# A change to a kernel

A Trainium2 kernel in Tile. Each change is traced through the code before it is run; then its result is given, and at the end why.

## The inputs

From the reference program:

~~~python
D_MODEL = 1024
BATCH = 1
SEQ = 256
DEPTH = 1
MEM_LEN = 256
HEAD_DIM = 64
MIX_WIDTH = D_MODEL
DA_WIDTH = MIX_WIDTH // 2
SB_WIDTH = MIX_WIDTH - DA_WIDTH
DA_HEADS = DA_WIDTH // (2 * HEAD_DIM)
DA_V = 2 * HEAD_DIM
SB_HEADS = SB_WIDTH // HEAD_DIM
DA_Q_COLS = DA_HEADS * 2 * HEAD_DIM
DA_K_COLS = DA_HEADS * 2 * HEAD_DIM
DA_V_COLS = DA_HEADS * DA_V
SB_COLS = SB_HEADS * HEAD_DIM
IN_COLS = DA_Q_COLS + DA_K_COLS + DA_V_COLS + 3 * SB_COLS
ROT_DIM = HEAD_DIM // 4
ROPE_THETA = 500000.0
X_HEADS = 4
X_HEAD_DIM = D_MODEL // X_HEADS
D_FF = 4 * D_MODEL
Q_BLOCK = 128
EPS = 1e-6
CHUNK = 64
MLA_HEADS = 8
MLA_Q_RANK = 384
MLA_KV_RANK = 256
MLA_NOPE = 64
MLA_ROPE = 32
MLA_V = 64
MLA_QK = MLA_NOPE + MLA_ROPE
ROPE_THETA_2 = 10000.0
RWKV_HEADS = 8
RWKV_HEAD = 64
RWKV_DIM = RWKV_HEADS * RWKV_HEAD
W_LORA = 64
A_LORA = 64
G_LORA = 128
LN_X_EPS = 64e-5
MIX_WIDTH_2 = MLA_HEADS * MLA_V + RWKV_DIM
MLA_COLS = MLA_Q_RANK + MLA_KV_RANK + MLA_ROPE
PEER_HEADS = 8
def setup_inputs(seed=0):
    out = dict(first_inputs(seed))
    for name, value in second_inputs(seed + 1).items():
        if name != "x":
            out[name + "_2"] = value
    return out
def setup_inputs(seed=0):
    import zlib
    import numpy as np
    out = dict(_drawn_inputs(seed))
    spreads = {}
    factors = {'g_subln': 2.806,
     'g_cross': 7.766,
     'g_mem': 6.357,
     'g_cq_2': 5.359,
     'g_qnorm_2': 5.255,
     'g_knorm_2': 5.545,
     'g_attn_out_2': 24.994,
     'ln_x_w_2': 51.645,
     'ln_x_b_2': 55.638,
     'g_ffn_2': 18.121,
     'r_k_2': 3.914}
    for name, (base, spread) in spreads.items():
        noise = np.random.default_rng([zlib.crc32(name.encode()), seed]).standard_normal(out[name].shape)
        drawn = base * np.exp(spread * noise) if base else spread * noise
        out[name] = __import__('jax').numpy.asarray(drawn.astype(out[name].dtype))
    for name, factor in factors.items():
        out[name] = (out[name] * factor).astype(out[name].dtype)
    return out
~~~

## The kernel

This version passes the check below. Parts that the changes do not touch are left out, as marked.

~~~python
import math
from contextlib import ExitStack
import numpy as np
import concourse.bass as bass
import concourse.tile as tile
from concourse import mybir
F32 = mybir.dt.float32
F32R = mybir.dt.float32r
BF = mybir.dt.bfloat16
F16 = mybir.dt.float16
I32 = mybir.dt.int32
U32 = mybir.dt.uint32
AF = mybir.ActivationFunctionType
OP = mybir.AluOpType
AX = mybir.AxisListType
PSUM = bass.MemoryType.PSUM
P = 128
T = 256
D = 1024
KC = D // P
EPS = 1e-6
NEG = -1e30
GS = 2.0 ** 15
CB = 5 * P
TAIL_CUT = (1,)
CUTS_O = (6, 8)
FIRST = (8, 9, 10, 0, 4, 1, 5)
PER_D = 1
PER_S = 2
U_LAST = 8
XV_EARLY = 1
# ... lines 32 to 38 stand in the diff
MEM_AFTER = 3
MEM_IN = (11, 12, 13, 14, 15, 6, 7, 3)
PLAN = ((8, 0, 0, 0), (9, 0, 0, 0), (16, 0, 0, 0), (17, 0, 0, 0), (0, 0, 0, 0), (1, 0, 0, 0), (2, 0, 0, 0), (3, 0, 0, 0), (4, 0, 0, 0), (5, 0, 2, 0))
W2_PRIO = 1
LN_SET = "natural_log_exp_and_others"
RAW_BUFS = 3
HI_BUFS = 3
LO_BUFS = 2
U_STEPS = 3
GATE_PRIO = 300
ATT_BUFS = 2
LIN_PS = 4
AHEAD_A = 2
AHEAD_X = 1
# ... lines 53 to 62 left out
def _cols(v, width=None):
    v = np.asarray(v).reshape(-1)
    if v.size % P:
        v = np.concatenate([v, np.zeros(P - v.size % P, v.dtype)])
    return np.ascontiguousarray(v.reshape(-1, P).T)
def _stat(w):
    k, n = w.shape
    return np.ascontiguousarray(
        w.reshape(k // P, P, n // P, P).transpose(2, 1, 0, 3).reshape(n // P, P, k))
def _mov(w):
    k, n = w.shape
    return np.ascontiguousarray(
        w.reshape(k // 256, 2, P, n // 512, 512).transpose(3, 0, 2, 1, 4).reshape(n // 512, k // 256, P, 1024))
def _actT(x):
    t, d = x.shape
    return np.ascontiguousarray(x.T.reshape(d // P, P, t).transpose(1, 0, 2))
def _head(v):
    z = np.zeros(v.shape[:-1] + (16,), v.dtype)
    return np.concatenate([v[..., :80], z, v[..., 80:], z], axis=-1)
PV_LAYOUT = {}
def _pv(inputs):
    g = lambda n: np.asarray(inputs[n]).reshape(-1)
    items = [("g_mix", g("g_mix")), ("g_cross", g("g_cross")), ("g_mem", g("g_mem")), ("g_mlp", g("g_mlp")),
# ... lines 86 to 90 left out
    cols, at = [], 0
    for n, v in items:
        c = _cols(v)
        PV_LAYOUT[n] = (at, at + c.shape[1])
        at += c.shape[1]
        cols.append(c)
    return np.ascontiguousarray(np.concatenate(cols, axis=1))
CL = {}
def _consts():
    f = np.float32
    items = []
    i = np.arange(P)
    items.append(("ident", np.eye(P, dtype=f)))
    items.append(("ntri", -(i[:, None] >= i[None, :]).astype(f)))
    items.append(("nones", -np.ones((P, P), f)))
# ... lines 106 to 117 stand in the diff
    f1 = np.float32(500000.0) ** (-np.arange(0, 16, 2, dtype=f) / f(16))
    f2 = np.float32(10000.0) ** (-np.arange(16, dtype=f) / f(16))
    for b in (0, 64):
        inv[b:b + 8, 0] = -f1
        inv[b + 32:b + 40, 0] = f1
    inv[64:80, 1] = f2
    inv[96:112, 1] = -f2
    inv[:, 2] = i % 64 < 32
    inv[:, 3] = -(i % 64 >= 32).astype(f)
    items.append(("inv", inv))
    at, cols = 0, []
    for n, v in items:
        CL[n] = (at, at + v.shape[1])
        at += v.shape[1]
        cols.append(v)
    return np.ascontiguousarray(np.concatenate(cols, axis=1))
def prep(inputs):
    I = {k: np.asarray(v) for k, v in inputs.items()}
# ... lines 136 to 138 left out
    A["pos"] = np.ascontiguousarray(np.stack([I["positions"][0], I["positions_2"][0]]))
    A["pv"] = _pv(I)
    A["lam"] = np.ascontiguousarray(np.stack(
# ... lines 142 to 144 left out
    turn = (np.arange(0, 1024, 64)[:, None] + np.r_[0:8, 16:40, 8:16, 40:64]).reshape(-1)
    A["w_in_s"] = _stat(np.concatenate([w[:, 0:1024][:, turn], w[:, 1536:2560]], axis=1))
    A["w_in_m"] = _mov(np.concatenate([w[:, 1024:1536], w[:, 2560:3072]], axis=1))
# ... lines 148 to 155 left out
    z = lambda n: np.zeros((D, n), np.float32)
    A["w_in2"] = _stat(np.concatenate([w[:, :640], _head(np.concatenate([z(64), w[:, 640:672]], axis=1)), w[:, 672:]], axis=1))
    w = I["w_uq_2"][0]
    A["w_uq"] = np.ascontiguousarray(_head(w.reshape(3, P, 8, 96)).transpose(1, 2, 0, 3).reshape(P, 3, 1024).transpose(1, 0, 2))
    w = I["w_uk_2"][0]
    A["w_uk"] = np.ascontiguousarray(w.reshape(2, P, 8, 64).transpose(1, 2, 0, 3).reshape(P, 1024))
    w = I["w_uv_2"][0]
    A["w_uv"] = np.ascontiguousarray(w.reshape(2, P, 512).transpose(1, 0, 2).reshape(P, 1024))
    A["lora"] = np.ascontiguousarray(np.concatenate(
        [np.concatenate([I["w2_2"][0], I["a2_2"][0]], axis=0), I["g2_2"][0]], axis=1))
    A["w_o"] = _stat(I["w_o_2"][0])
    A["w_pq"] = _stat(I["w_pq_2"][0])
    A["keys"] = np.ascontiguousarray(I["sub_keys_2"][0].transpose(3, 0, 1, 2).reshape(P, 16 * P))
    u = I["expert_u_2"][0]
    A["eu"] = np.ascontiguousarray(u.reshape(P, P, KC, P).transpose(1, 3, 2, 0).reshape(P, P, D))
    A["ev"] = np.ascontiguousarray(I["expert_v_2"][0].reshape(P, P, D))
    return A
_pv({n: np.zeros(s, np.float32) for n, s in dict(
    g_mix=D, g_cross=D, g_mem=D, g_mlp=D, g_final=D, g_mix_2=D, g_ffn_2=D, g_subln=128, g_cq_2=384, g_ckv_2=256,
    g_attn_out_2=512, rwkv_mu_2=1792, w0_2=512, a0_2=512, k_k_2=512, k_a_2=512, r_k_2=512, ln_x_w_2=512,
    ln_x_b_2=512, g_qnorm_2=96, g_knorm_2=96).items()})
# ... lines 177 to 179 left out
def body(tc, A, out):
    nc = tc.nc
    V, S, G, PE = nc.vector, nc.scalar, nc.gpsimd, nc.tensor
    es = ExitStack()
    with es:
        const = es.enter_context(tc.tile_pool(name="const", bufs=1))
        wp = es.enter_context(tc.tile_pool(name="wp", bufs=1))
        psw = es.enter_context(tc.tile_pool(name="ps", bufs=1, space=PSUM))
# ... lines 188 to 192 left out
        def plin():
            return psw.tile([P, 512], F32, tag="lin", name=nm("lin"), bufs=LIN_PS)
        def pw(g=None):
            if g is None:
                turn[0] ^= 1
            return psw.tile([P, 512], F32, tag=f"w{turn[0] if g is None else g}", name=nm("w"), bufs=4 - LIN_PS // 2)
# ... lines 199 to 216 left out
        es.enter_context(tc.tile_pool(name="line", bufs=1, side="right")).tile([P, 24], F32, name="line")
# ... lines 218 to 228 left out
        st = s1.enter_context(tc.tile_pool(name="st1", bufs=1))
        ident, ones = (const.tile([P, P], F32, name=n) for n in ("ident", "ones"))
        cst1 = st.tile([P, CB - P], F32, name="cst1")
        cst = early.tile([P, CL["inv"][0] - CB], F32, name="cst")
# ... lines 233 to 236 left out
        inv = const.tile([P, 4], F32, name="inv")
# ... lines 238 to 244 left out
        def C(n):
            a, b = CL[n]
            if a < CB:
                return cst1[:, a - P:b - P]
            return cst[:, a - CB:b - CB]
        def pvc(n, j=0):
            a, _ = PV_LAYOUT[n]
# ... lines 252 to 287 left out
        def sweeps3(ps, ks, wh, wl, x, start, stop, wide=False):
# ... lines 289 to 298 left out
        def act_split(dst, src, j, scale=None):
# ... lines 300 to 324 left out
        def xslot(name, slot, shape):
            both = xpools[slot].tile([P, 2] + shape, F32, tag=f"x{slot}", name=nm(name))
            return [both[:, i] for i in range(2)]
# ... lines 328 to 340 left out
        def lin_part(ps, x, w, k, nb, c0, c1, first=True, wide=False):
# ... lines 342 to 412 left out
        def rsq(dst, ss, n, eps=EPS, newton=None, tag="n", light=False, am=None):
# ... lines 414 to 426 left out
        def sumsq(pool, src, j, k, ps, mat=None, scale=None, bufs=2, pool_engine=False):
            q = pool.tile([P, T], F32, tag="sq" if bufs == 2 else "sq0", name=nm("sq"), bufs=bufs)
# ... lines 429 to 441 left out
                q = self.acc if self.n == 0 and not last else self.pool.tile([P, T], F32, tag="sq", name=nm("sq"), bufs=2)
# ... lines 443 to 527 left out
        V.tensor_scalar(rb8, rb, 0.125, None, op0=OP.mult)
# ... lines 529 to 577 left out
        at = s2.enter_context(tc.tile_pool(name="att", bufs=ATT_BUFS, reuse_waits="tile"))
# ... lines 579 to 585 left out
        def diff_head(h):
            sc_ = [pw(), pw()]
            for q in range(2):
                for c in range(2):
                    cs = slice(c * 64, c * 64 + 64)
# ... lines 591 to 625 left out
            sq = at.tile([P, T], F32, tag="sq", name=nm("sq"))
# ... lines 627 to 634 left out
        def stick_pair(j):
            zs, sps = [], []
            for i in range(2):
                rs = slice(i * 64, i * 64 + 64)
# ... lines 639 to 677 left out
        def chain(fn, ns):
            for n in ns:
                yield from fn(n)
# ... lines 681 to 708 left out
        mix(chain(stick_pair, range(4)), [wk(nb) for nb in range(8)] + [lambda n=n: lin_tok(ms, A["w_xv"], [n], evv) for n in range(XV_EARLY)], PER_S)
# ... lines 710 to 714 left out
        st = s3.enter_context(tc.tile_pool(name="st3", bufs=1))
# ... lines 716 to 724 left out
                    t_ = self.pool.tile([P, T], F32, tag="rt", name=nm("rt"), bufs=2)
# ... lines 726 to 737 left out
        s4 = ExitStack()
        at = s4.enter_context(tc.tile_pool(name="xatt", bufs=2))
        xo = xpair("xo", 1)
        def xhead(h):
            pT = [at.tile([P, 2, T], F32R, tag="xpT" + p, name=nm("xpT"), bufs=4) for p in "hl"]
            for q in range(2):
                s_ = pw()
# ... lines 745 to 794 left out
        ml = s5.enter_context(tc.tile_pool(name="mlp", bufs=1))
# ... lines 796 to 798 left out
        a_ = Pair(ml.tile([P, 32, 2, T], F32R, name="a"))
        def evup(nb, u):
            sq = ml.tile([P, T], F32, tag="usq", name=nm("usq"), bufs=2)
            V.scalar_tensor_tensor(sq, u, 0.0, u, op0=OP.max, op1=OP.mult)
            act_split(a_, sq, nb)
        lin_T(xs2, A["w_up"], KC, range(32), evup, wide=ml)
# ... lines 805 to 810 left out
        ss5 = SumSq(ml, KC, "5")
        class Res2(Res):
            def __call__(self, nb, ps):
                super().__call__(nb, ps)
                hg = ml.tile([P, T], F32, tag="hg", name=nm("hg"), bufs=2)
                S.activation(hg, xt[:, nb], AF.Copy, scale=pvc("g_final", nb))
                nc.sync.dma_start(spill[:, nb], hg)
                ss5.add(hg)
        res = Res2(ml, xs5, lambda j: gg[:, j:j + 1], mul=rl2)
        lin_T(a_, A["w_down"], 32, range(8), res, wide=ml)
        m5 = ml.tile([P, T], F32, name="m5")
        ss4 = res.sq.ps(True)
# ... lines 823 to 825 left out
        last = rsq(r5, m5, D, eps=0.0, newton=ml)
        r4 = early.tile([P, T], F32, name="r4")
        rsq(r4, ss4[:, :T], D, newton=ml)
        s5.close()
        s6 = ExitStack()
        ml = s6.enter_context(tc.tile_pool(name="mla", bufs=2, side="right", reuse_waits="tile"))
        st = s6.enter_context(tc.tile_pool(name="st6", bufs=1, reuse_waits="tile"))
        R, K = xt[:, 0:4], xt[:, 4:8]
        Vc = st.tile([P, 4, T], F32, name="Vc")
        kro = ml.tile([P, T], F32, name="kro", bufs=1)
        wag = st.tile([P, 2, T], F32, name="wag")
        wa, gl = wag[:, 0], wag[:, 1]
        lora = st.tile([P, 1024], F32, tag="KR", name="lora", bufs=2)
# ... lines 839 to 841 left out
        ssk = [SumSq(ml, 3), None]
        rk2 = ml.tile([P, T], F32, name="rk2", bufs=1)
        ecol = ml.tile([P, 4], F32, name="ecol", bufs=1)
        def ev2(nb, ps):
            if nb < 5:
                c = ml.tile([P, T], F32, tag="prd", name=nm("cq"))
                V.tensor_tensor(c, ps, r5, op=OP.mult)
                i, dst, g = (nb, cqp, "g_cq") if nb < 3 else (nb - 3, ckp, "g_ckv")
                act_split(dst, c, i, pvc(g, i))
                i = nb // 3
                ssk[i].add(c)
                if nb == 2:
                    p_ = ssk[0].col()
                    for i in range(2):
                        V.tensor_scalar(ecol[:, 2 * i:2 * i + 2], p_[:, 0:2], EPS / 384, EPS * EPS, op0=OP.mult, op1=OP.add)
                    ssk[1] = SumSq(ml, 2)
                elif nb == 4:
                    rsq(rk2, ssk[1].ps(True)[:, :T], 256, newton=ml, tag="n96")
            elif nb == 5:
                V.tensor_tensor(kro[64:], ps[64:], r5[64:], op=OP.mult)
            else:
                b = nb - 6
                pr = ml.tile([P, T + 1], F32, tag="pr", name=nm("pr"))
                G.memset(pr[:, 0:1], 0.0)
                V.tensor_tensor(pr[:, 1:], ps, r5, op=OP.mult)
                d = ml.tile([P, T], F32, tag="prd", name=nm("prd"))
                G.tensor_tensor(d, pr[:, :T], pr[:, 1:], op=OP.subtract)
# ... lines 869 to 874 stand in the diff
            G.memset(rst[:, 64 * c:64 * c + 1], 0.0)
        sa_, ia_ = CL["sT"][0] - CB, CL["iT"][1] - CB
        m2 = cst[:, sa_:ia_].rearrange("p (a t) -> p a t", a=2)
        idb = ident[:, None].to_broadcast([P, 4, P])
        f3 = lambda p: p.rearrange("p (h t) -> p h t", h=4)
        par = lambda h: slice((h % 2) * 64, (h % 2) * 64 + 64)
        def gates():
            S.activation(wa[0:64], wa[0:64], AF.Tanh)
            S.activation(gl, gl, AF.Sigmoid)
        gt = [st.tile([P, 2, T], F32, name="gt0"), wag]
        def gate_out(g):
            for j in (2 * g, 2 * g + 1):
                p_ = pw(g)
                PE.matmul(p_[:, :T], lhsT=lora[:, 512 + j * P:512 + j * P + P], rhs=gl, start=True, stop=True)
                S.activation(gt[j // 2][:, j % 2], p_[:, :T], AF.Copy)
        blk_in = [nc.dram_tensor(f"blk_in{g}", (8, 8, 16, 16), F32, kind="Internal").ap() for g in range(2)]
        blk_out = [nc.dram_tensor(f"blk_out{g}", (8, 2, 8, 16, 16), F32, kind="Internal").ap() for g in range(2)]
        def rwkv(g):
            gs = slice(2 * g, 2 * g + 2)
            t4 = lambda tag: st.tile([P, 2, 2, T], F32, name=f"{tag}{g}")
            fl = lambda a: a.rearrange("p a t -> p (a t)")
            p21 = st.tile([P, 4, 2, T], F32, name=f"p21{g}")
            p1, p2, p3 = p21[:, 2:4], p21[:, 0:2], t4("p3")
            sw, Ls, sa, kk, ksq, Lam = p1[:, 0], p1[:, 1], p2[:, 0], p2[:, 1], p3[:, 0], p3[:, 1]
            for i in range(2):
                j = 2 * g + i
                js = slice(j * P, j * P + P)
                for dst, rs, b in ((sw, slice(0, 64), "w0"), (sa, slice(64, 128), "a0")):
                    p_ = pw(g)
                    PE.matmul(p_[:, :T], lhsT=lora[rs, js], rhs=wa[rs], start=True, stop=True)
                    S.activation(dst[:, i], p_[:, :T], AF.Sigmoid, bias=pvc(b, j))
            yield
            for i in range(2):
                V.tensor_tensor_scan(Ls[:, i], rst, sw[:, i], 0.0, op0=OP.mult, op1=OP.add)
            V.tensor_tensor(sw, Ls, sw, op=OP.subtract)
            S.activation(sw, sw, AF.Exp, scale=-CDEC)
            S.activation(Lam, Ls, AF.Exp, scale=-CDEC)
            S.activation(Ls, Ls, AF.Exp, scale=CDEC)
            yield
            for i in range(2):
                j = 2 * g + i
                V.tensor_scalar(kk[:, i], K[:, j], pvc("k_k", j), None, op0=OP.mult)
                S.activation(ksq[:, i], K[:, j], AF.Square, scale=pvc("k_k", j))
            p_ = pw(g)
            PE.matmul(p_, lhsT=bones, rhs=ksq, start=True, stop=True)
            V.tensor_scalar(fl(ksq), p_, 1e-24, None, op0=OP.max)
            S.activation(ksq, ksq, AF.Ln, scale=2.0 ** 20)
            S.activation(ksq, ksq, AF.Exp, scale=-0.5, bias=LN20)
            V.tensor_tensor(kk, kk, ksq, op=OP.mult)
            yield
            kr = st.tile([P, 2, 2, T], F32, name=f"kr{g}")
            V.tensor_tensor(kr[:, :, 0], sw, kk, op=OP.mult)
            V.tensor_tensor(kr[:, :, 1], Lam, R[:, gs], op=OP.mult)
# ... lines 928 to 930 left out
            G.tensor_tensor(kk, kk, Ls, op=OP.mult)
            kp = sa
            for i in range(2):
                j = 2 * g + i
                V.tensor_scalar(kp[:, i], sa[:, i], 1.0, pvc("k_a", j), op0=OP.subtract, op1=OP.mult)
                V.scalar_tensor_tensor(kp[:, i], kp[:, i], 1.0, K[:, j], op0=OP.add, op1=OP.mult)
                V.scalar_tensor_tensor(R[:, j], R[:, j], pvc("r_k", j), kp[:, i], op0=OP.mult, op1=OP.mult)
            G.tensor_tensor(kp, kp, Ls, op=OP.mult)
            beta, khat = kk, kp
            yield
            KR = st.tile([P, 2, 4, 2, 64], F32, tag="KR", name=nm("KR"), bufs=2)
            tk = st.tile([P, 3, 2, 256], F32, name=f"tk{g}")
            for i, src in enumerate((Vc[:, gs], kr[:, :, 0], beta, khat)):
                p_ = pw(g)
                for t in range(2):
                    for jj in range(2):
                        o_ = (2 * t + jj) * P
                        if i:
                            PE.transpose(p_[:, o_:o_ + P], src[:, jj, t * P:t * P + P], ident)
                        else:
                            PE.matmul(p_[:, o_:o_ + P], lhsT=src[:, jj, t * P:t * P + P], rhs=C("cent"), start=o_ == 0,
                                      stop=o_ == 3 * P, skip_group_check=True)
                if i == 1:
                    S.activation(KR[:, :, :, 0], p_.rearrange("p (t h d) -> p t h d", t=2, h=4), AF.Copy)
                else:
                    S.activation(tk[:, (i + 2) % 4], p_.rearrange("p (t c) -> p t c", t=2), AF.Copy)
# ... lines 957 to 965 stand in the diff
                    for i in range(2):
                        for pr_, c in ((0, 0), (1, 1), (0, 1), (1, 0)):
                            rs, ts = par(pr_), slice(t * P + c * 64, t * P + c * 64 + 64)
# ... lines 969 to 995 stand in the diff
            for b in (2, 4, 8):
                n, bb = 8 // b, [64, b, b, b]
                t1 = st.tile([64, 64], F32, tag=f"t1{g}", name=nm("t1"))
                cut = lambda a, q: a[:, q * b ** 3:(q + 1) * b ** 3].rearrange("p (i j k) -> p i j k", i=b, j=b)
                lo_, hi_ = ([slice(2 * b * q + o, 2 * b * q + o + b) for q in range(n)] for o in (0, b))
                for q in range(n):
                    V.tensor_tensor(cut(prod, q), U_[:, lo_[q], hi_[q]][:, :, None].to_broadcast(bb),
                                    W_[:, hi_[q], hi_[q]].rearrange("p k j -> p j k")[:, None].to_broadcast(bb), op=OP.mult)
                V.tensor_reduce(t1[:, :n * b * b], prod[:, :n * b ** 3].rearrange("p (x k) -> p x k", k=b), axis=AX.X, op=OP.add)
                for q in range(n):
                    tq = t1[:, q * b * b:(q + 1) * b * b].rearrange("p (k j) -> p j k", k=b)
                    V.tensor_tensor(cut(prod, q), W_[:, lo_[q], lo_[q]][:, :, None].to_broadcast(bb),
                                    tq[:, None].to_broadcast(bb), op=OP.mult)
                    V.tensor_reduce(W_[:, lo_[q], hi_[q]], cut(prod, q), axis=AX.X, op=OP.add, negate=True)
            V.tensor_copy(U_, W_.rearrange("p r c -> p c r"))
# ... lines 1011 to 1018 stand in the diff
            PE.matmul(pb, lhsT=bones, rhs=R[:, gs], start=True, stop=True)
            V.tensor_tensor(fl(Vc[:, gs]), pb, fl(Vc[:, gs]), op=OP.mult)
            for i in range(2):
                j = 2 * g + i
                if B_POOL:
                    G.tensor_scalar(Vc[:, j], Vc[:, j], pvc("ln_b", j), None, op0=OP.add)
                    G.tensor_tensor(Vc[:, j], Vc[:, j], gt[g][:, i], op=OP.mult)
                else:
                    V.scalar_tensor_tensor(Vc[:, j], Vc[:, j], pvc("ln_b", j), gt[g][:, i], op0=OP.add, op1=OP.mult)
                G.tensor_scalar(gt[g][:, i], gt[g][:, i], pvc("ln_w", j), None, op0=OP.mult)
# ... lines 1029 to 1140 stand in the diff
                ps = p2_[:, i.start * T:i.stop * T]
                PE.matmul(ps, lhsT=bones, rhs=sq[:, i], start=i.start == 0, stop=i.stop == 2, skip_group_check=True)
                rsq(fl(rr_[:, i]), ps, 64, 64e-5)
                V.tensor_tensor(Yc[:, i], Yc[:, i], rr_[:, i], op=OP.mult)
                V.tensor_tensor(Yc[:, i], Yc[:, i], Vc[:, gs][:, i], op=OP.add)
                S.activation(yh[:, i], Yc[:, i], AF.Copy)
                V.tensor_tensor(yl[:, i], Yc[:, i], yh.bitcast(F32)[:, i], op=OP.subtract)
            yield
        def mla():
            rk2c = ml.tile([P, 16], F32, name="rk2c", bufs=1)[:, 0:2]
            rcol(rk2c, rk2)
            mv = [ml.tile([P, 512], F32, name=f"mv{i}", bufs=1) for i in range(2)]
            wh, wl = slab(A["w_uv"])
            for t in range(2):
                ps = plin()
                ts = slice(t * P, t * P + P)
                for k in range(2):
                    ks = slice(k * 512, k * 512 + 512)
                    tok3(ps, ckp[0][:, k, ts], ckp[1][:, k, ts], wh[:, ks], wl[:, ks], k == 0, k == 1)
                S.activation(mv[t], ps, AF.Copy, scale=rk2c[:, t:t + 1])
            rr, ra, rb_ = slice(64, P), slice(64, 96), slice(96, P)
            krg, kr2 = (ml.tile([P, T], F32, tag="pr", name=nm("kr")) for _ in range(2))
            V.tensor_tensor(krg[rr], kro[rr], tabs[rr, 2], op=OP.mult)
            for o_, i_ in ((ra, rb_), (rb_, ra)):
                V.tensor_tensor(kr2[o_], kro[i_], tabs[i_, 3], op=OP.mult)
            V.tensor_tensor(krg[rr], krg[rr], kr2[rr], op=OP.add)
            wuk = slab(A["w_uk"])
            b2 = lambda a: a[:, None].to_broadcast([a.shape[0], 2, T])
            two = lambda n, bufs=1: ml.tile([P, 2, T], F32, tag=n, name=nm(n), bufs=bufs)
            ksq, kgu = two("ksq"), two("kgu")
            S.activation(ksq[rr], b2(kro[rr]), AF.Square)
            G.tensor_copy(kgu[rr], b2(krg[rr]))
            yield
            spans = ((0, P), (P, 3 * P))
            wuq = [None]
            def qscale(qf):
                S.activation(qf, qf, AF.Square)
                p_ = plin()
                for i in range(4):
                    PE.matmul(p_[:, i:i + 1], lhsT=qf[:, i // 2, (i % 2) * P:(i % 2) * P + P], rhs=ones[:, 0:1], start=i == 0,
                              stop=i == 3, skip_group_check=True)
                c = ml.tile([P, 3, 4], F32, tag="qsc", name=nm("qsc"))
# ... lines 1183 to 1185 left out
                S.activation(r, r, AF.Exp, scale=-0.5)
# ... lines 1187 to 1190 left out
            def scale_keys():
                f2 = lambda a: a.rearrange("p a t -> p (a t)")
                p_ = plin()
                PE.matmul(p_, lhsT=ones, rhs=ksq, start=True, stop=True)
                r, am = (ml.tile([P, 512], F32, tag="n96" + n, name=nm("n96"), bufs=1) for n in "ab")
# ... lines 1196 to 1199 left out
            def scores(i, qg, kg, r):
                s_ = plin()
                PE.matmul(s_[:, 0:P], lhsT=qg[:, i, 0:P], rhs=kg[:, i, 0:P], start=True, stop=False, skip_group_check=True)
                PE.matmul(s_[:, P:3 * P], lhsT=qg[:, i, P:T], rhs=kg[:, i], start=False, stop=True, skip_group_check=True)
                V.memset(s_.rearrange("p (b c k) -> p b c k", b=2, c=4)[0:64, :, 1], NEG)
                sm = ml.tile([P, 6], F32, tag="msm", name=nm("msm"))
                e = ml.tile([P, 3 * P], F32, tag="me", name=nm("me"))
                for q, (k0, k1) in enumerate(spans):
                    V.tensor_reduce(sm[:, q:q + 1], s_[:, k0:k1], axis=AX.X, op=OP.max, negate=True)
                    V.tensor_tensor(sm[:, q:q + 1], sm[:, q:q + 1], r[:, 2 * i + q:2 * i + q + 1], op=OP.mult)
                    S.activation(e[:, k0:k1], s_[:, k0:k1], AF.Exp, scale=r[:, 2 * i + q:2 * i + q + 1], bias=sm[:, q:q + 1],
# ... lines 1211 to 1225 left out
            def outputs(j, pTs):
# ... lines 1227 to 1232 left out
                sq = ml.tile([P, T], F32, tag="sq", name=nm("sq"), bufs=2)
# ... lines 1234 to 1240 left out
            def project(j):
# ... lines 1242 to 1251 left out
                S.activation(qf, ps.rearrange("p (a t) -> p a t", a=2), AF.Copy)
                ps = plin()
# ... lines 1254 to 1259 left out
                S.activation(kgu[0:64], ksq[0:64], AF.Copy, scale=pvc("g_kn")[0:64])
                S.activation(ksq[0:64], ksq[0:64], AF.Square)
                return qf, qg
            def rotate(qf, qg):
                t2 = ml.tile([P, 2, T], F32, tag="n96b", name=nm("mt2"), bufs=1)
                for o_, i_ in ((ra, rb_), (rb_, ra)):
                    V.tensor_tensor(t2[o_], qf[i_], b2(tabs[i_, 1]), op=OP.mult)
                G.tensor_tensor(qg, qf, b2(tabs[:, 0]), op=OP.mult)
                G.tensor_tensor(qg[rr], qg[rr], t2[rr], op=OP.add)
            prev = None
            for j in range(5):
                if j < 4:
                    qf, qg = project(j)
                    yield
# ... lines 1274 to 1278 left out
                yield
# ... lines 1280 to 1284 left out
                yield
# ... lines 1286 to 1289 left out
        lo_engines[:] = [{"V": V, "G": G}[c] for c in LO2S]
        r0, r1, m_ = rwkv(0), rwkv(1), mla()
        go = lambda it, n=1: [next(it, None) for _ in range(n)]
# ... lines 1293 to 1304 left out
        gate_out(1)
        go(r0)
        w2([6, 7, 14, 15])
        go(r0, 2)
        go(r1)
        w2([12, 13])
        go(r1)
        for nb, *steps in PLAN:
            w2([nb])
            for it, n in zip((r0, r1, m_), steps):
                with tc.high_priority(offset=W2_PRIO):
                    go(it, n)
        y2 = tuple(Blocks([None] * 4) for _ in "hl")
        for p, y_ in zip("hl", y2):
# ... lines 1319 to 1325 stand in the diff
        rounds = 0
        while live or rounds <= R1_LAG:
            if rounds == R1_LAG:
                live.append((r1, 1))
            rounds += 1
            for it, n in list(live):
                for _ in range(n):
                    with tc.high_priority(offset=prio[it]):
                        end = next(it, done) is done
                    if end:
                        live.remove((it, n))
                        break
        lo_engines[:] = [V]
        lo2.ahead(AHEAD_O)
        s6.close()
        RESE = G
        xs6 = xpair("xs6", 2)
        s7 = ExitStack()
        st = s7.enter_context(tc.tile_pool(name="st7", bufs=1))
        for j in (0, 2, 1, 3):
            nc.sync.dma_start(xt[:, 2 * j:2 * j + 2], spill[:, 2 * j:2 * j + 2])
            RESE.tensor_tensor(xt[:, 2 * j:2 * j + 2], xt[:, 2 * j:2 * j + 2], r4[:, None].to_broadcast([P, 2, T]), op=OP.mult)
# ... lines 1348 to 1351 left out
        rsq(rf, res.sq.ps(True)[:, :T], D, newton=st)
# ... lines 1353 to 1355 left out
        GA = gap.tile([P, P, T], F32, name="GA")
# ... lines 1357 to 1399 left out
        G.iota(io, pattern=[[1, P]], base=0, channel_multiplier=0, allow_small_or_imprecise_dtypes=True)
# ... lines 1401 to 1481 left out
        def g_group(g, first, parts, done):
            ps = [pw(i) for i in range(2)]
            with tc.high_priority(offset=GATE_PRIO):
                for i in range(8):
                    p_, o_ = ps[i // 4], (i % 4) * P
# ... lines 1487 to 1496 left out
        def u_pair(c, td, wide):
            ks = [(k, slice(k * P, k * P + P)) for k in range(KC)]
            dst = GA[:, c:c + 2]
# ... lines 1500 to 1521 left out
        ng, first, rows_ = 0, None, []
        for c in range(0, P, 2):
# ... lines 1524 to 1529 left out
            else:
# ... lines 1531 to 1534 left out
                rows_ = [g_rows(g) for g in range(ng, max(ng, want))]
# ... lines 1536 to 1543 left out
        for c in range(0, P, 2):
# ... lines 1545 to 1551 left out
            if c == P - 2:
                vs = [slab(A["ev"][:, c + i]) for i in range(2)]
                for t in range(2):
                    ts = slice(t * P, t * P + P)
                    for d in range(2):
                        ds = slice(d * 512, d * 512 + 512)
# ... lines 1558 to 1560 left out
            for i in range(2):
                vh, vl = slab(A["ev"][:, c + i])
                for t in range(2):
                    ts = slice(t * P, t * P + P)
                    for d in range(2):
                        ds = slice(d * 512, d * 512 + 512)
                        PE.matmul(acc[t][d], lhsT=wh_[:, i, ts], rhs=vh[:, ds], start=c + i == 0, stop=False, skip_group_check=True)
                        PE.matmul(acc[t][d], lhsT=wh_[:, i, ts], rhs=vl[:, ds], start=False, stop=False, skip_group_check=True)
                    for d in range(2):
                        ds = slice(d * 512, d * 512 + 512)
# ... lines 1571 to 1587 left out
~~~

## The check

Each version is built for the chip and then run in the instruction-level simulator with its race detector on. The run must end, and the outputs must be finite and agree with the reference within bounds. A version can fail by a data race, a semaphore race, a deadlock, NaN or inf, wrong values, a read of memory that it has not written, or a refusal by the build. The simulator fills memory that was never written with NaN and refuses most reads of bytes that still belong to an earlier tile. Tile gives a tile its slot at its first write; tiles of one tag take their slots in the order in which the code first writes them, while other ready work may be reordered; a deadlock over slots is found when the kernel is built. The race detector takes semaphore waits and drains, with what follows from them, as order. Queue order serves between TensorE's matmuls and transposes, except in the row-tile case below; on another engine it does not order a compute instruction's write after an earlier compute instruction's read, whatever the distance. It also counts as data races, when nothing orders them, two engines on one PSUM bank and 32-partition quadrant, reads included; two matmuls from different row tiles of one tiling mode into one bank and quadrant; and two Pool instructions in which different Q7 cores both read or both write the same 16 partitions, the cores being counted from each operand's start partition. A wait on an engine's compute instruction covers its earlier compute instructions. Most reads of SBUF or PSUM bytes last written under another tensor's name are refused, padding included.

## Change 1, to the kernel above

~~~diff
--- before.py
+++ after.py
@@ -32,7 +32,6 @@
 HEAD_PRIO = 1
 HB_AT = 0
 B_POOL = 0
-KB_POOL = 0
 X_W = 6
 X_S = 5
 MEM_PER = 4
@@ -106,12 +105,10 @@
     items.append(("caus", np.where(i[None, :] <= i[:, None], 0, NEG).astype(f)))
     items.append(("strictT", np.where(i[:, None] < i[None, :], 0, NEG).astype(f)))
     items.append(("bones", (i[:, None] // 64 == i[None, :] // 64).astype(f)))
-    same = i[:, None] // 64 == i[None, :] // 64
-    items.append(("sT", (same & (i[:, None] < i[None, :])).astype(f)))
-    items.append(("iT", (same & (i[:, None] <= i[None, :])).astype(f)))
-    for b in (16,):
-        m = (i[:, None] // (2 * b) == i[None, :] // (2 * b)) & (i[:, None] // b < i[None, :] // b)
-        items.append((f"m{b}", m.T.astype(f)))
+    k, j = i[:, None] % 64, np.arange(64)[None, :]
+    items.append(("sT", (k < j).astype(f)))
+    items.append(("iT", (k <= j).astype(f)))
+    items.append(("m16", ((k // 32 == j // 32) & (j // 16 < k // 16)).astype(f)))
     items.append(("id2", (i[:, None] % 64 == np.arange(64)[None, :]).astype(f)))
     items.append(("cent", np.eye(P, dtype=f) - (i[:, None] // 64 == i[None, :] // 64).astype(f) / f(64)))
     inv = np.zeros((P, 4), f)
@@ -869,6 +866,7 @@
                 dst = (R[:, b] if b < 4 else K[:, b - 4] if b < 8 else Vc[:, b - 8] if b < 12 else wa if b == 12 else gl)
                 V.scalar_tensor_tensor(dst, d, pvc("mu", b), pr[:, 1:], op0=OP.mult, op1=OP.add)
         CDEC = math.exp(-0.5)
+        done = object()
         rst = ml.tile([P, T], F32, tag="me", name="rst")
         G.memset(rst, 1.0)
         for c in range(4):
@@ -957,9 +955,10 @@
             bt, kt, vt = (tk[:, i] for i in range(3))
             yield
             if g == 0:
-                AB, KB = (st.tile([P, 2, 4, 2, P], F32, name=n) for n in ("AB0", "KB0"))
+                AB, KB = (st.tile([P, 2, 4, 2, 64], F32, name=n) for n in ("AB0", "KB0"))
             else:
-                AB, KB = xslot("AB", 2, [2, 4, 2, P])
+                AB, KB = (a.rearrange("p t n s -> p (t n s)")[:, :1024].rearrange("p (t h a s) -> p t h a s", t=2, h=4, a=2)
+                          for a in xslot("AB", 2, [2, 8, P]))
             for dst, lh in ((AB, beta), (KB, khat)):
                 for t in range(2):
                     ps = [pw(g), pw(g)]
@@ -969,27 +968,21 @@
                             PE.matmul(ps[pr_][par(c), i * P:i * P + P].rearrange("p (a s) -> p a s", a=2), lhsT=lh[rs, i, ts],
                                       rhs=kr[rs, i, :, ts], start=i == 0, stop=i == 1, skip_group_check=True)
                     for pr_ in range(2):
-                        bc = [P, 2, 2, 2, 64]
-                        o_ = dst[:, t, pr_:4:2].rearrange("p h a (c s) -> p h a c s", c=2)
-                        s_ = ps[pr_][:, :T].rearrange("p (h a s) -> p h a s", h=2, a=2)[:, :, :, None].to_broadcast(bc)
-                        m_ = m2.rearrange("p a (c s) -> p a c s", c=2)[:, None].to_broadcast(bc)
-                        if dst is AB or not KB_POOL:
-                            V.tensor_tensor(o_, s_, m_, op=OP.mult)
-                        else:
-                            S.activation(o_, s_, AF.Copy)
-                            G.tensor_tensor(o_, o_, m_, op=OP.mult)
+                        V.tensor_tensor(dst[:, t, pr_:4:2], ps[pr_][:, :T].rearrange("p (h a s) -> p h a s", h=2, a=2),
+                                        m2[:, None].to_broadcast([P, 2, 2, 64]), op=OP.mult)
                 if dst is AB:
                     flat = p3.rearrange("p a b t -> p (a b t)")[0:64]
                     ux, w_, prod = flat[:, 0:256], flat[:, 256:512], flat[:, 512:1024]
                     for d in range(8):
-                        ds = slice(16 * d, 16 * d + 16)
+                        ds, dc = slice(16 * d, 16 * d + 16), slice(16 * (d % 4), 16 * (d % 4) + 16)
                         nc.sync.dma_start(blk_in[g][d].rearrange("a r c -> r a c"),
-                                          AB[ds].rearrange("p t h a c -> p (t h) a c")[:, :, 0, ds])
+                                          AB[ds].rearrange("p t h a c -> p (t h) a c")[:, :, 0, dc])
                     nc.sync.dma_start(ux, blk_in[g].rearrange("d a r c -> (d a) (r c)"))
                     G.memset(w_, 0.0)
                     G.memset(w_[:, 0:256:17], 1.0)
                 yield
-            G.memset(p21, 0.0)
+            ZX = fl(p1.rearrange("p a b t -> p (a b) t")).rearrange("p (z a s) -> p z a s", z=2, a=8)
+            G.memset(p1, 0.0)
             sqr = lambda a: a.rearrange("p (r c) -> p r c", r=16)
             U_, W_ = sqr(ux), sqr(w_)
             V.tensor_scalar(w_[:, 1:256:34], ux[:, 1:256:34], -1.0, None, op0=OP.mult)
@@ -1011,8 +1004,8 @@
             for i, src in ((1, w_), (0, ux)):
                 nc.sync.dma_start(blk_out[g][:, i].rearrange("d a r c -> d a (r c)"), src)
             for d in range(8):
-                ds = slice(16 * d, 16 * d + 16)
-                nc.sync.dma_start(p21[ds].rearrange("p a b (c t) -> p (a b c) t", c=2)[:, :, ds],
+                ds, dc = slice(16 * d, 16 * d + 16), slice(16 * (d % 4), 16 * (d % 4) + 16)
+                nc.sync.dma_start(ZX[ds].rearrange("p z a s -> p (z a) s")[:, :, dc],
                                   blk_out[g][d].rearrange("z a r c -> r (z a) c"))
             yield
             pb = pw(g)
@@ -1029,112 +1022,102 @@
             p_ = pw(g)
             for t in range(2):
                 for h in range(4):
-                    PE.matmul(p_[:, (4 * t + h) * 64:(4 * t + h + 1) * 64], lhsT=KB[:, t, h, 0],
-                              rhs=vt[:, t, h * 64:h * 64 + 64], start=t + h == 0, stop=t + h == 4,
-                              skip_group_check=True)
+                    for c in range(2):
+                        PE.matmul(p_[par(c), (4 * t + h) * 64:(4 * t + h + 1) * 64], lhsT=KB[par(c), t, h, 0],
+                                  rhs=vt[par(c), t, h * 64:h * 64 + 64], start=t + h == 0, stop=t + h == 4,
+                                  skip_group_check=True)
             S.activation(KR[:, :, :, 1], p_.rearrange("p (t h d) -> p t h d", t=2, h=4), AF.Copy)
             yield
-            z4 = lambda p: p.rearrange("p a b (c t) -> p (a b) c t", c=2).rearrange("p a c t -> p (a c) t").rearrange(
-                "p (t h) s -> p t h s", t=2)
-            Z, X, Q = z4(p1), z4(p2), z4(p3)
-            mk = C("m16")[:, None].to_broadcast([P, 4, P])
-            for t in range(2):
+            X, Z = (ZX[:, z].rearrange("p (t h) s -> p t h s", t=2) for z in range(2))
+            q = p3.rearrange("p a b t -> p (a b t)")
+            Q1 = q[:, 512:].rearrange("p (t h s) -> p t h s", t=2, h=4)
+            Q = q.rearrange("p (t h s) -> p t h s", t=2, h=4)
+            s4 = lambda p: p[:, :T].rearrange("p (h s) -> p h s", h=4)
+            mk = C("m16")[:, None].to_broadcast([P, 4, 64])
+            def chunks(t, lh, rh, n=64):
                 p_ = pw(g)
                 for i in range(4):
-                    PE.matmul(p_[:, i * P:i * P + P], lhsT=AB[:, t, i, 0], rhs=X[:, t, i], start=i == 0, stop=i == 3,
-                              skip_group_check=True)
-                V.tensor_tensor(Q[:, t], f3(p_), mk, op=OP.mult)
-            yield
+                    for c in range(2):
+                        PE.matmul(p_[par(c), i * n:i * n + n], lhsT=lh[par(c), t, i], rhs=rh[par(c), t, i], start=i == 0,
+                                  stop=i == 3, skip_group_check=True)
+                return p_
+            A0 = AB[:, :, :, 0]
             for t in range(2):
-                p_ = pw(g)
-                for i in range(4):
-                    PE.matmul(p_[:, i * P:i * P + P], lhsT=Q[:, t, i], rhs=Z[:, t, i], start=i == 0, stop=i == 3,
-                              skip_group_check=True)
-                V.tensor_tensor(Z[:, t], Z[:, t], f3(p_), op=OP.subtract)
+                V.tensor_tensor(Q1[:, t], s4(chunks(t, A0, X)), mk, op=OP.mult)
+            yield
+            for t in range(2):
+                V.tensor_tensor(Z[:, t], Z[:, t], s4(chunks(t, Q1, Z)), op=OP.subtract)
             yield
             hd = lambda a: a.rearrange("p h a d -> p h (a d)")
             for t in range(2):
-                p_ = pw(g)
-                for i in range(4):
-                    PE.matmul(p_[:, i * P:i * P + P], lhsT=Z[:, t, i], rhs=KR[:, t, i], start=i == 0, stop=i == 3,
-                              skip_group_check=True)
-                S.activation(Q[:, t], f3(p_), AF.Copy, scale=inv[:, 2:3])
+                S.activation(Q[:, t], f3(chunks(t, Z, KR, P)), AF.Copy, scale=inv[:, 2:3])
             yield
             for t in range(2):
-                p_ = pw(g)
-                for i in range(4):
-                    PE.matmul(p_[:, i * P:i * P + P], lhsT=AB[:, t, i, 0], rhs=Q[:, t, i], start=i == 0, stop=i == 3,
-                              skip_group_check=True)
-                V.scalar_tensor_tensor(hd(KR[:, t]), f3(p_), inv[:, 3:4], hd(KR[:, t]), op0=OP.mult, op1=OP.add)
-            yield
-            KU = KB[:, :, :, 0].rearrange("p t h (a d) -> p t h a d", a=2)
+                V.scalar_tensor_tensor(hd(KR[:, t]), f3(chunks(t, A0, Q, P)), inv[:, 3:4], hd(KR[:, t]), op0=OP.mult, op1=OP.add)
+            yield
+            KU = p2.rearrange("p a b t -> p (a b t)").rearrange("p (t h a d) -> p t h a d", t=2, h=4, a=2)
             for t in range(2):
-                p_ = pw(g)
-                for i in range(4):
-                    PE.matmul(p_[:, i * P:i * P + P], lhsT=Z[:, t, i], rhs=KR[:, t, i], start=i == 0, stop=i == 3,
-                              skip_group_check=True)
-                S.activation(KB[:, t, :, 0], f3(p_), AF.Copy, scale=-1.0)
-            yield
-            rt = kr[:, :, 1]
-            p_ = pw(g)
-            for t in range(2):
-                for h in range(4):
-                    o_ = (2 * t + h // 2) * P
-                    PE.matmul(p_[par(h), o_:o_ + P], lhsT=KU[:, t, h, 0], rhs=AB[:, t, h, 1], start=t == 0 and h < 2,
-                              stop=t == 1 and h > 1, skip_group_check=True)
-            sj = lambda a: a.rearrange("p j (t s) -> p j t s", t=2)
-            V.tensor_tensor(sj(rt), p_.rearrange("p (t j s) -> p j t s", t=2, j=2), sj(rt), op=OP.add)
+                S.activation(hd(KU[:, t]), f3(chunks(t, Z, KR, P)), AF.Copy, scale=-1.0)
+            yield
             mn = lambda a: fl(a)[:, :3 * P].rearrange("p (c j d) -> p c j d", c=3, j=2)
             M, N = mn(R[:, gs]), mn(K[:, gs])
             pj = lambda p: p.rearrange("p (j d) -> p j d", j=2)
-            pa, pb = pw(g), pw(g)
+            pa, pb = plin(), plin()
             pn, pm = (pa[:, 0:P], pb[:, 0:P], pa[:, P:2 * P]), (None, pb[:, P:2 * P], pa[:, 2 * P:3 * P])
             hh = [(par(h), slice((h // 2) * 64, (h // 2) * 64 + 64), slice(h * 64, h * 64 + 64), h) for h in range(4)]
-            for c in (1, 0, 2):
-                t, cs = c // 2, slice((c % 2) * 64, (c % 2) * 64 + 64)
+            def states(c):
+                t, cs = c // 2, par(c)
                 for rs, o_, h64, h in hh:
-                    PE.matmul(pn[c][rs, o_], lhsT=kt[cs, t, h64], rhs=vt[cs, t, h64], start=c < 2 and h < 2, stop=False,
-                              skip_group_check=True)
+                    yield PE.matmul(pn[c][rs, o_], lhsT=kt[cs, t, h64], rhs=vt[cs, t, h64], start=c < 2 and h < 2, stop=False,
+                                    skip_group_check=True)
                 for rs, o_, h64, h in hh:
-                    PE.matmul(pn[c][rs, o_], lhsT=bt[cs, t, h64], rhs=KU[cs, t, h, 1], start=False, stop=False,
-                              skip_group_check=True)
+                    yield PE.matmul(pn[c][rs, o_], lhsT=bt[cs, t, h64], rhs=KU[cs, t, h, 1], start=False, stop=False,
+                                    skip_group_check=True)
                 if c > 0:
                     for rs, o_, h64, h in hh:
-                        PE.matmul(pm[c][rs, o_], lhsT=KU[cs, t, h, 0], rhs=bt[cs, t, h64], start=False, stop=False,
-                                  skip_group_check=True)
+                        yield PE.matmul(pm[c][rs, o_], lhsT=KU[cs, t, h, 0], rhs=bt[cs, t, h64], start=False, stop=False,
+                                        skip_group_check=True)
+            rows_ = [states(1), chain(states, (0, 2))]
+            while rows_:
+                rows_ = [r_ for r_ in rows_ if [next(r_, done) for _ in range(2)][-1] is not done]
+            rt = kr[:, :, 1]
+            po = [pw(g), pw(g)]
+            for i in range(3):
+                for t in range(2):
+                    for h in range(4):
+                        o_ = (i < 2) * T + (2 * t + h // 2) * 64
+                        for c in range(2):
+                            PE.matmul(po[c][par(h), o_:o_ + 64],
+                                      lhsT=KU[par(c), t, h, 2 - i] if i else vt[par(c), t, h * 64:h * 64 + 64],
+                                      rhs=(AB if i else KB)[par(c), t, h, 1], start=i + t == 0 and h < 2,
+                                      stop=i + t == 3 and h > 1, skip_group_check=True)
+            ch = lambda a, c: a.rearrange("p j (t c s) -> p t j c s", t=2, c=2)[:, :, :, c]
+            pt = lambda p: p.rearrange("p (t j s) -> p t j s", t=2, j=2)
             ld = lambda c: lend[:, :, c:c + 1].to_broadcast([P, 2, 64])
             V.tensor_tensor(N[:, 0], pj(pn[0]), ld(0), op=OP.mult)
             for c in (1, 2):
                 V.tensor_tensor(M[:, c], pj(pm[c]), C("id2")[:, None].to_broadcast([P, 2, 64]), op=OP.add)
+            for c in range(2):
+                V.tensor_tensor(ch(rt, c), pt(po[c][:, :T]), ch(rt, c), op=OP.add)
             yield
             for c in range(1, 3):
                 for rs, o_, h64, h in hh:
                     PE.matmul(pn[c][rs, o_], lhsT=M[rs, c, h // 2], rhs=N[rs, c - 1, h // 2], start=False, stop=h > 1,
                               skip_group_check=True)
                 V.tensor_tensor(N[:, c], pj(pn[c]), ld(c), op=OP.mult)
-            p_ = pw(g)
-            for t in range(2):
-                for i in range(2):
-                    for h in range(4):
-                        rs, o_, h64 = par(h), (2 * t + h // 2) * P, slice(h * 64, h * 64 + 64)
-                        PE.matmul(p_[rs, o_:o_ + P], lhsT=KU[:, t, h, 1] if i else vt[:, t, h64],
-                                  rhs=(AB if i else KB)[:, t, h, 1], start=t + i == 0 and h < 2, stop=False,
-                                  skip_group_check=True)
             for c in range(1, 4):
                 for h in range(4):
-                    rs, o_ = par(h), (2 * (c // 2) + h // 2) * P + (c % 2) * 64
-                    PE.matmul(p_[rs, o_:o_ + 64], lhsT=N[rs, c - 1, h // 2], rhs=rt[rs, h // 2, c * 64:c * 64 + 64],
-                              start=False, stop=c == 3 and h > 1, skip_group_check=True)
+                    rs, o_ = par(h), T + (2 * (c // 2) + h // 2) * 64
+                    PE.matmul(po[c % 2][rs, o_:o_ + 64], lhsT=N[rs, c - 1, h // 2], rhs=rt[rs, h // 2, c * 64:c * 64 + 64],
+                              start=False, stop=c > 1 and h > 1, skip_group_check=True)
             Yc, sq, rr_ = p1[:, 0], p1[:, 1], p2[:, 0]
-            jt = lambda a: a.rearrange("p j (t s) -> p t j s", t=2)
-            pt = p_.rearrange("p (t j s) -> p t j s", t=2, j=2)
             for p, y_ in zip("hl", y2):
                 y_.tiles[2 + g] = x0("y2", p, 2 + g)
             yh, yl = (y_.tiles[2 + g] for y_ in y2)
             cuts = [slice(i, i + 1) for i in range(2)] if g in TAIL_CUT else [slice(0, 2)]
-            for i in cuts:
-                S.activation(jt(sq)[:, :, i], pt[:, :, i], AF.Square)
-                V.tensor_tensor(jt(Yc)[:, :, i], pt[:, :, i], jt(gt[g])[:, :, i], op=OP.mult)
+            for c in range(2):
+                S.activation(ch(sq, c), pt(po[c][:, T:]), AF.Square)
+                V.tensor_tensor(ch(Yc, c), pt(po[c][:, T:]), ch(gt[g], c), op=OP.mult)
             yield
             p2_ = pw(g)
             for i in cuts:
@@ -1319,7 +1302,6 @@
             y_.tiles[:2] = [x0("y2", p, i) for i in range(2)]
         go(r0, PRE0)
         go(r1, PRE1)
-        done = object()
         live = [(r0, 1), (m_, MLA_STEPS)]
         prio = {r0: R0_PRIO, m_: MLA_PRIO, r1: R1_PRIO}
         lo2 = Lin2(y2, A["w_o"], None, [0, 1, 4, 5, 2, 3, 6, 7], cuts=CUTS_O)
~~~

### Trace

1. Hunks in order.
- `KB_POOL` is removed.
- `sT`, `iT` and `m16` shrink to [128, 64].
- `done` moves up.
- `AB`/`KB` become [P,2,4,2,64]; for g=1 they are cut from `xslot`.
- In the mask multiply the PSUM operand loses its broadcast, and the `blk_in` column becomes `dc`.
- `ZX` is a view of `p1`, and the memset covers `p1` only.
- The `blk_out` load goes to `ZX[ds]`.
- The `KB`·`vt` product is split into `par(c)` halves in one `p_`.
- The new `chunks` helper does the same split.
- `KU` moves to `p2`.
- `pa`, `pb` move to tag `lin`, interleaved through `states`.
- `po[0]`, `po[1]` (tag `w{g}`) replace two `p_` tiles, and the readers use `ch`/`pt`.
- The old `done` is removed.

2. Constants. `m2 = cst[:, sa_:ia_]` spans 128 columns, so it is [P,2,64], and its broadcast [P,2,2,64] matches `dst[:, t, pr_:4:2]`.
- In `ps[pr_][par(c), ...]` partition p holds token p%64 of chunk c and the columns are tokens of that chunk, so `k < j` is the old diagonal block.
- The old `m16` transposed was: same 32-block and column//16 < row//16. The new line is this modulo 64.
- `CB = 5 * P` covers ident, ntri, nones, caus and strictT, so it is unaffected.

3. `xslot("AB", 2, [2, 8, P])` holds 2·2·8·128 = 4096 fp32, and the old shape held 2·2·4·2·128 = 4096, so tag `x2` keeps its size. The first 1024 elements of each half are fully written over t = 0, 1 and pr_ = 0, 1, and nothing reads beyond them.

4. Block DMAs.
- d=0: ds 0:16, dc 0:16.
- d=3: ds 48:64, dc 48:64.
- d=4: ds 64:80, dc 0:16.
- d=7: ds 112:128, dc 48:64.

These are the diagonal blocks of each chunk. `ZX` is [P,2,8,64], which is 1024 elements, all of `p1`. `G.memset(p1, 0.0)` zeroes it before the loads. z=0 is `X` and z=1 is `Z`, as before, where `p21[:, 0:2]` (p2, X) came first. Does `p2` need its lost memset? `beta` and `khat` sit there, and `S.activation(hd(KU[:, t]), ...)` overwrites 512 elements per t, all 1024, before any `KU` read. The use of `lend` in lines 928 to 930 is left out.

5. The `KB`·`vt` product. Are two row tiles writing one bank and quadrant?
- c=0: operands on SBUF partitions 0:64, output on PSUM partitions 0:64.
- c=1: operands on 64:128, output on 64:128.

The Trainium skill, "TensorE: Matmul & The Clock Gate", says the row tile follows the operands' start partition and the column tile follows the output's. The tiles are therefore (0,0) and (64,64), in one bank but in quadrants 0-1 and 2-3, and each quadrant sees one row tile. `start=t + h == 0` is true for both c at t=h=0. The Trainium skill, "PSUM — Partial Sum Buffer", says a first matmul clears the bits of the bank only on the quadrants it writes. So c=1 leaves c=0's bits alone, and later column blocks find clear bits and overwrite.

6. `chunks` has the same pairing, with `start=i == 0` for both halves.
- n=64 fills columns 0:256, which is what `s4` reads. n=128 fills 0:512, which is what `f3` reads.
- `KR[par(c), t, i]` is [64,2,64], 128 moving columns.
- `Q1` occupies q[512:1024], with t=0 at 512:768 and t=1 at 768:1024. Both are consumed by the `Z` update before `Q[:, 1]` overwrites 512:1024. All are accesses to the one tile `p3`, which Tile tracks.
- The earlier `ux`, `w_` and `prod` in `p3[0:64]` are also tracked, and the DMA reads of `ux`/`w_` precede the `Q` writes.
- The full-width products were block-diagonal in `AB` and `Z`, so the halves give the same sums. `inv[:, 2:3]` and `inv[:, 3:4]` stay per partition.

7. `states` interleaving. `states(1)` yields 12 matmuls and the chain yields 8 + 12 = 20, taken two at a time.
- c=1 (rows 64:128) writes only `pb`. Its first two (h=0, 1) have start and cover all four quadrants.
- c=0 and c=2 (rows 0:64) write only `pa`. The c=0 starts come first in the chain. c=2 writes `pa[:, P:2P]` and `pa[:, 2P:3P]` onto clear bits.

Each bank receives one row tile.

8. `po`. Trip i=0, t=0, h=0 has o_=256, and h=2 has o_=320. t=1 gives 384 and 448. i=1 adds `KU[...,1]`·`AB[...,1]` on the same columns. i=2 writes `KU[...,0]`·`AB[...,1]` at 0, 64, 128 and 192. Start fires at i=t=0 for h=0 and h=1, per c, which clears the whole bank, and i=2 overwrites cleared columns. Bank `po[c]` gets only row tile `par(c)` here. `pt` and `ch` both give [P,2,2,64] in (t, j, s) order.

9. Later matmuls with row tile `par(h)`. Take `PE.matmul(po[c % 2][rs, o_:o_ + 64], lhsT=N[rs, ...])`, c=2, h=1: row tile 64 into `po[0]` quadrants 2-3, which step 8 wrote from row tile 0. Queue order does not serve there, so a wait is needed.
- `lhsT=N[rs, c - 1]` is written by `V.tensor_tensor(N[:, ...])`, and `rhs=rt` is written by `V.tensor_tensor(ch(rt, c), pt(po[c][:, :T]), ...)`.
- For c=2 the columns 128:192 of `rt` come from `ch(rt, 0)`, which waits on the i=2 matmuls into `po[0]`. These are the last writes there and cover the earlier ones.
- For c=1 and c=3, `ch(rt, 1)` gives the same chain for `po[1]`.
- `pn[1]` in `pb`, h=0 (row 0 after row 64): `M[rs, 1]` is written by the V read of `pm[1]` in `pb`, after the last `states(1)` matmul.
- `pn[2]` in `pa`, h=1: `M[:, 2]` reads `pm[2]`, the last writes of the chain.

Among these late matmuls the row tile equals the output half.

10. Engines on one bank. `S.activation(ch(sq, c), ...)` and `V.tensor_tensor(ch(Yc, c), ...)` both read `po[c]`. They fall within one PSUM tensor, where Tile serializes same-bank pairs of two engines. The same tracking orders the V reads of `pn[0]` and `po[c][:, :T]` against later TensorE writes. `Yc` and `sq` overwrite `p1` after the last `Z` read, and `rr_` overwrites `KU` after its last matmul.

11. Slots.
- Tag `w{g}` has 4 − 4//2 = 2 slots. `po` takes both and is fully read before `p2_ = pw(g)`.
- Tag `lin` has 4 slots, and `pa`, `pb` are held across one `yield`. Others writing `lin` in that window are the mla stream, the other `rwkv`, and `lo2`.
- `R1_LAG`, `PRE0`, `PRE1` and the `Lin2` body are left out, so the peak count cannot be formed.
- `mla`'s printed tiles are evacuated at once. Both `rwkv` streams together hold four slots only if their stages coincide, and an mla tile first written after both pairs would then wait on a release whose instructions do not depend on it.

12. Weighing. Shapes, coverage, start flags and sums agree in steps 2 to 8. The riskiest new access is the row-tile change on `po` in step 9, closed by `V.tensor_tensor(ch(rt, c), pt(po[c][:, :T]), ch(rt, c), op=OP.add)`, whose result the late matmuls read. What remains is a slot deadlock on `lin`, which the printed lines do not establish, and a detector complaint on the half-split matmuls, which step 5 places in different quadrants. The forecast is a pass.

Verdict before the run: it passes the check (chance of passing: 66 in 100).

### Result

The version passed the check. It also gave the right result on a Trainium2 chip.

## Why change 1 passed

A near version failed with a data race:

~~~text
PsumBankConflict: PSUM bank conflict (core 0): PE WRITE(w_1121_6606) and the earlier PE WRITE(w_1121_6606) both use PSUM bank 7, partitions 0-31, and nothing orders them: the earlier instruction is PE instruction #3831 and engine PE is only synchronized with PE instructions through #3772. PSUM collision: two Tensor Engine matmuls from different row tiles (stationary operands at SBUF partitions 64 and 0, tiling mode 64x64) write the same PSUM bank quadrant (partitions 0-63 and 0-63) without ordering. The PE array runs different row tiles of one tiling mode concurrently; on trn2 this is NRT error 1004 (PSUM_COLLISION) at 4 or more fp32 columns per matmul and silently wrong sums at 1-2 columns. [cut]
~~~

From that version to this one (the hunks that bear on the fault; 2 others are left out):

~~~diff
--- before.py
+++ after.py
@@ -1062,20 +1060,8 @@
                 S.activation(hd(KU[:, t]), f3(chunks(t, Z, KR, P)), AF.Copy, scale=-1.0)
             yield
-            rt = kr[:, :, 1]
-            pc = [pw(g), pw(g)]
-            for t in range(2):
-                for h in range(4):
-                    o_ = (2 * t + h // 2) * 64
-                    for c in range(2):
-                        PE.matmul(pc[c][par(h), o_:o_ + 64], lhsT=KU[par(c), t, h, 0], rhs=AB[par(c), t, h, 1],
-                                  start=t == 0 and h < 2, stop=t == 1 and h > 1, skip_group_check=True)
-            ch = lambda a, c: a.rearrange("p j (t c s) -> p t j c s", t=2, c=2)[:, :, :, c]
-            pt = lambda p: p[:, :T].rearrange("p (t j s) -> p t j s", t=2, j=2)
-            for c in range(2):
-                V.tensor_tensor(ch(rt, c), pt(pc[c]), ch(rt, c), op=OP.add)
             mn = lambda a: fl(a)[:, :3 * P].rearrange("p (c j d) -> p c j d", c=3, j=2)
             M, N = mn(R[:, gs]), mn(K[:, gs])
             pj = lambda p: p.rearrange("p (j d) -> p j d", j=2)
-            pb, pa = pw(g), pw(g)
+            pa, pb = plin(), plin()
             pn, pm = (pa[:, 0:P], pb[:, 0:P], pa[:, P:2 * P]), (None, pb[:, P:2 * P], pa[:, 2 * P:3 * P])
             hh = [(par(h), slice((h // 2) * 64, (h // 2) * 64 + 64), slice(h * 64, h * 64 + 64), h) for h in range(4)]
@@ -1095,8 +1081,23 @@
             while rows_:
                 rows_ = [r_ for r_ in rows_ if [next(r_, done) for _ in range(2)][-1] is not done]
+            rt = kr[:, :, 1]
+            po = [pw(g), pw(g)]
+            for i in range(3):
+                for t in range(2):
+                    for h in range(4):
+                        o_ = (i < 2) * T + (2 * t + h // 2) * 64
+                        for c in range(2):
+                            PE.matmul(po[c][par(h), o_:o_ + 64],
+                                      lhsT=KU[par(c), t, h, 2 - i] if i else vt[par(c), t, h * 64:h * 64 + 64],
+                                      rhs=(AB if i else KB)[par(c), t, h, 1], start=i + t == 0 and h < 2,
+                                      stop=i + t == 3 and h > 1, skip_group_check=True)
+            ch = lambda a, c: a.rearrange("p j (t c s) -> p t j c s", t=2, c=2)[:, :, :, c]
+            pt = lambda p: p.rearrange("p (t j s) -> p t j s", t=2, j=2)
             ld = lambda c: lend[:, :, c:c + 1].to_broadcast([P, 2, 64])
             V.tensor_tensor(N[:, 0], pj(pn[0]), ld(0), op=OP.mult)
             for c in (1, 2):
                 V.tensor_tensor(M[:, c], pj(pm[c]), C("id2")[:, None].to_broadcast([P, 2, 64]), op=OP.add)
+            for c in range(2):
+                V.tensor_tensor(ch(rt, c), pt(po[c][:, :T]), ch(rt, c), op=OP.add)
             yield
             for c in range(1, 3):
@@ -1105,17 +1106,7 @@
                               skip_group_check=True)
                 V.tensor_tensor(N[:, c], pj(pn[c]), ld(c), op=OP.mult)
-            po = [pw(g), pw(g)]
-            for t in range(2):
-                for i in range(2):
-                    for h in range(4):
-                        rs, o_, h64 = par(h), (2 * t + h // 2) * 64, slice(h * 64, h * 64 + 64)
-                        for c in range(2):
-                            PE.matmul(po[c][rs, o_:o_ + 64], lhsT=KU[par(c), t, h, 1] if i else vt[par(c), t, h64],
-                                      rhs=(AB if i else KB)[par(c), t, h, 1], start=t + i == 0 and h < 2, stop=False,
-                                      skip_group_check=True)
-            PE.matmul(po[1][0:64, 0:1], lhsT=zero, rhs=ones[:, 0:1], start=False, stop=False, skip_group_check=True)
             for c in range(1, 4):
                 for h in range(4):
-                    rs, o_ = par(h), (2 * (c // 2) + h // 2) * 64
+                    rs, o_ = par(h), T + (2 * (c // 2) + h // 2) * 64
                     PE.matmul(po[c % 2][rs, o_:o_ + 64], lhsT=N[rs, c - 1, h // 2], rhs=rt[rs, h // 2, c * 64:c * 64 + 64],
                               start=False, stop=c > 1 and h > 1, skip_group_check=True)
~~~

The weak spot is `po[c % 2]`. Its early matmuls use row tile `par(c)`, its late ones `par(h)`, so `po[1]` partitions 0:64 are written from SBUF partition 64, then from partition 0. The message states the rule: different row tiles of one tiling mode need ordering on one bank quadrant. The Trainium skill, "PSUM — Partial Sum Buffer", agrees.

The order comes from `V.tensor_tensor(ch(rt, c), pt(po[c][:, :T]), ch(rt, c), op=OP.add)`. It reads the `i` = 2 matmuls, the last early writes into `po[c]`. Each late matmul reads its result as `rhs=rt[...]`, and a wait covers earlier TensorE instructions.

In the near version that add read `pt(pc[c])`, another tile. `po` was filled after `N[:, c]` was computed, so neither late operand depended on the early `po` writes. The message (row tiles 64 and 0, mode 64x64, partitions 0-63, a `w` tile) fits `po[1]`: early c=1, even-h matmuls write it from 64 and late even-h ones from 0. The other printed `w` tile that both row tiles write there, `pb`, is ordered through `M[:, 1]`. The `lhsT=zero` matmul between them added no wait.

The earlier passing kernel needed none: its early writes had 128-row operands such as `KU[:, t, h, 1]`, another tiling mode. Moving `pa`, `pb` to `plin()` frees both `w{g}` slots for `po`. The chip run was right; no run with shifted timing is shown.

The trace in hindsight. The forecast was right, by the real cause. Step 9 decided it: it found the row-tile switch on `po` and closed it with the `ch(rt, c)` add, the line that differs in the near version. Recounts hold: 4096 and 1024 elements, 12 and 8 + 12 = 20 matmuls, offsets 256, 320, 384, 448 and 0, 64, 128, 192, two slots per `w{g}`. Step 4 rested on left-out lines for `lend`; step 11 left the `lin` peak unformed and guessed that release would follow. The result settles both, and step 12's doubt about the half-split matmuls.

To carry over. When a change splits 128-row matmuls into 64-row halves, list the row tile of every matmul into each PSUM bank and quadrant. Wherever the row tile changes within one tiling mode on one bank and quadrant, find an operand of the later matmul that another engine wrote after waiting on the earlier ones, or add a wait or an explicit drain.
